# Two-layer conditioned backbone with recurrent, masked and differential attention plus feed-forward

A Trainium2 kernel in Tile, and a series of changes to it. Each change is traced through the code, then its result is given.

The kernel carries 640 columns (512 plus 128) of a 1,024-feature activation, as eight 128-partition slices, through two layers that each end in a gated feed-forward network. Large projections split weights and activations into a high F32R part and a remainder, and `proj` sums three matmul products in PSUM; ScalarE (for odd slices in `HNorm.done`, VectorE) makes the high part while VectorE or GpSimd subtracts. Each `ada_chunk` call fills four of the 48 columns of `ada[l]`, and each `ada_gain` call turns eight of them into scales in `gsc`; twelve of the twenty chunks listed in `ADA` run in `dense_b`, the other eight inside the first `ffn`. Rotating tile pools such as `TT`, `U`, `WR` and `WS` hold the buffers. Semaphores are derived from the tile accesses in code order, while `tc.cur_priority` steers the choice among ready instructions.

## The inputs

The reference program's inputs, by name, type and shape:

~~~text
x_prompt: float32 [1, 128, 1024]
x_sample: float32 [1, 512, 1024]
c: float32 [1, 1024]
cache_na_k: float32 [1, 1, 128, 8, 64]
cache_na_v: float32 [1, 1, 128, 8, 64]
state_rwkv: float32 [1, 1, 2, 8, 64, 64]
cache_diff_k: float32 [1, 1, 128, 8, 128]
cache_diff_v: float32 [1, 1, 128, 8, 128]
c_ctx: float32 [1024]
w_ada: float32 [2, 1024, 6144]
b_ada: float32 [2, 6144]
norm_mix: float32 [2, 1024]
norm_ffn: float32 [2, 1024]
norm_final: float32 [1024]
w_in_even: float32 [1, 1024, 3328]
w_out_even: float32 [1, 1024, 1024]
na_rpb: float32 [1, 8, 15, 31]
rw_mu: float32 [1, 2, 1792]
rw_w0: float32 [1, 2, 512]
rw_w2: float32 [1, 2, 64, 512]
rw_a0: float32 [1, 2, 512]
rw_a2: float32 [1, 2, 64, 512]
rw_kk: float32 [1, 512]
rw_ka: float32 [1, 512]
rw_bonus: float32 [1, 2, 8, 64]
rw_g2: float32 [1, 128, 512]
rw_lnw: float32 [1, 512]
rw_lnb: float32 [1, 512]
w_qkv_diff: float32 [1, 1024, 3072]
w_out_diff: float32 [1, 1024, 1024]
diff_lam_q: float32 [1, 2, 64]
diff_lam_k: float32 [1, 2, 64]
diff_subln: float32 [1, 128]
ffn_w1: float32 [2, 1024, 2816]
ffn_w3: float32 [2, 1024, 2816]
ffn_w2: float32 [2, 2816, 1024]
~~~

## The kernel

This version passes the check below. Parts that the changes do not touch are left out, as marked.

~~~python
import math
from contextlib import ExitStack
import numpy as np
import concourse.bass as bass
import concourse.tile as tile
from concourse import mybir
from concourse._compat import with_exitstack
F32 = mybir.dt.float32
F32R = mybir.dt.float32r
I32 = mybir.dt.int32
AF = mybir.ActivationFunctionType
ALU = mybir.AluOpType
AX = mybir.AxisListType
PSUM = bass.MemoryType.PSUM
P = 128
D = 1024
KT = D // P
TS = 512
TP = 128
T = TS + TP
HT = T // 2
GW = 64
NFF = 22
HFF = NFF // 2
NCH = T // 64
LAST = 3
NTN = 8
NTD = 8
NWS = 3
NADA = 12
LB = 1
LC = 1
WMAX = KT * P
NEG = -1.0e30
NORM_EPS = 1e-6
GN_EPS = 64e-5
LAM_INIT = 0.8 - 0.6 * math.exp(-0.3 * 1)
CDEC = math.exp(-0.5)
RPW = 64
NA_TILES = ((0, 2), (0, 3), (1, 3), (2, 2))
NA_KIND = (0, 1, 1, 2)
NA_COFF = (16, 0, 0, 0)
NA_MW = (256, 384, 256)
NA_MO = (0, 256, 640)
ADA = [(0, n) for n in range(4, 12)] + [(1, n) for n in range(12)]
SMALL = {}
_o = 0
for _n, _w in (("norm", 40), ("bada", 96), ("mu", 28), ("w0", 8), ("a0", 8), ("kk", 4), ("ka", 4),
# ... lines 49 to 51 left out
NSMALL = _o
CONST = {}
# ... lines 54 to 58 left out
NCONST = _o
NKEEP = CONST["ind8"][0]
def bc(ap, pos, n):
    l = [list(x) for x in ap.ap]
    l.insert(pos, [0, n])
    return bass.AP(ap.tensor, ap.offset, l)
@with_exitstack
def tile_backbone(ctx: ExitStack, tc: tile.TileContext, I, O, stop=99):
    nc = tc.nc
    V, A, G, PE, SY = nc.vector, nc.scalar, nc.gpsimd, nc.tensor, nc.sync
    const = ctx.enter_context(tc.tile_pool(name="const", bufs=1))
    SM = ctx.enter_context(tc.tile_pool(name="SM", bufs=4))
    uid = [0]
    def nm(s):
        uid[0] += 1
        return f"{s}{uid[0]}"
    cur = {"lo": V}
    def unit(shape, dt=F32, name="u"):
        return cur["u"].tile(shape, dt, tag="u", name=nm(name))
    def tmp(shape, dt=F32, name="t", pool=None):
        return (pool or cur["t"]).tile(shape, dt, tag="t", name=nm(name))
    def dbg(name, ap):
        if name in O:
            SY.dma_start(O[name], ap)
    small = const.tile([P, NSMALL], F32, name="small")
    SY.dma_start(small, I["small"])
    cst = const.tile([P, NKEEP], F32, name="cst")
    SY.dma_start(cst, I["const"][:, 0:NKEEP])
    def sv(n):
        o, w = SMALL[n]
        return small[:, o:o + w]
    def cv(n):
        o, w = CONST[n]
        return cst[:, o:o + w] if o < NKEEP else cur["cst"][:, o - NKEEP:o - NKEEP + w]
    ident, e0, gm = cv("ident"), cv("e0"), cv("gm")
    ones32 = const.tile([P, 32], F32, name="ones32")
    G.memset(ones32, 1.0)
    ada = [const.tile([P, 48, 2], F32, name="ada0"), const.tile([P, 48, 2], F32, name="ada1")]
    gsc = const.tile([P, 4, KT, 2], F32, name="gsc")
    def ps1(pool, name="ps"):
        return pool.tile([P, 512], F32, tag="ps", name=nm(name))
    def ps2(pool, name="pp"):
        return pool.tile([P, 2, 512], F32, tag="pp", name=nm(name))
    def pair(pool, name="pr"):
        return [ps1(pool, name), ps1(pool, name)]
    def hv(ap, h):
        return ap[:, HT * h:HT * h + HT]
    cs = const.tile([P, KT, 32], F32, name="cs")
    G.memset(cs, 0.0)
    A.activation(cs[:, :, 0:2], sv("c").rearrange("p (k s) -> p k s", s=2), AF.Silu)
    def ada_chunk(l, n, pool, tp=None):
        wts = []
        for k in range(KT):
            w = tmp([P, 512], name="wa", pool=tp)
            SY.dma_start(w, I["w_ada"][l, n, :, k, :])
            wts.append(w)
        pa, pt = (ps1(pool, "pa"), ps1(pool, "pt")) if pool is not None else psum("s")
        for hi in range(2):
            for g in range(4):
                k = g + 4 * hi
                PE.matmul(pa[32 * g:32 * g + 32, :], lhsT=cs[:, k, :], rhs=wts[k],
                          start=hi == 0, stop=hi == 1, skip_group_check=True)
        sb = tmp([P, 512], name="adas", pool=tp)
        A.copy(sb, pa)
        for j in range(4):
            PE.transpose(pt[:, 128 * j:128 * j + 128], sb[:, 128 * j:128 * j + 128], ident)
        V.tensor_reduce(out=ada[l][:, 4 * n:4 * n + 4, :],
                        in_=pt.rearrange("p (j g m) -> p j m g", j=4, g=4)[:, :, 0:2, :], axis=AX.X, op=ALU.add)
        b = sv("bada")[:, 48 * l + 4 * n:48 * l + 4 * n + 4]
        V.tensor_tensor(ada[l][:, 4 * n:4 * n + 4, :], ada[l][:, 4 * n:4 * n + 4, :], bc(b, 2, 2), ALU.add)
    def ada_gain(l, which):
        i = 2 * l + which
        g = sv("norm")[:, 8 * i:8 * i + 8]
        V.scalar_tensor_tensor(out=gsc[:, i], in0=ada[l][:, 24 * which + 8:24 * which + 16, :], scalar=1.0,
                               in1=bc(g, 2, 2), op0=ALU.add, op1=ALU.mult)
    def rsqrt4(pss, eps, scale, floor=None, np_=P, ng=4, pool=None):
        pool = pool or SM
        m = pool.tile([P, 160], F32, tag="rm", name=nm("rm"), bufs=1)[0:np_]
        if floor is not None:
            V.tensor_scalar_max(m, pss, floor)
        else:
            V.tensor_scalar(m, pss, scale, eps, op0=ALU.mult, op1=ALU.add)
        s = pool.tile([P, 160], F32, tag="rs", name=nm("rs"), bufs=1)[0:np_]
        V.tensor_scalar(s.bitcast(I32), m.bitcast(I32), -0.5, float(0x5F3759DF), op0=ALU.mult, op1=ALU.add)
        t = pool.tile([P, 160], F32, tag="rt", name=nm("rt"), bufs=1)[0:np_]
        for _ in range(3):
            V.tensor_tensor(t, s, s, ALU.mult)
            V.scalar_tensor_tensor(out=t, in0=t, scalar=-0.5, in1=m, op0=ALU.mult, op1=ALU.mult)
            V.scalar_tensor_tensor(out=s, in0=t, scalar=1.5, in1=s, op0=ALU.add, op1=ALU.mult)
        r4 = (tmp([P, T], name="r4").rearrange("p (a b) -> p a b", a=4) if pool is not SM else
              SM.tile([P, 4, 160], F32, tag="r4", name=nm("r4"), bufs=1))[0:np_, 0:ng]
        V.tensor_tensor(r4, bc(s, 1, ng), bc(gm[0:np_, 0:ng], 2, 160), ALU.mult)
        return r4.rearrange("p a b -> p (a b)")
    def norm_apply(xs, pr, i, shift):
        hh, hl = [], []
        for u in range(KT // 2):
            a = unit([P, 2, T], F32R, "hh")
            b = unit([P, 2, T], F32R, "hl")
            for j in range(2):
                k = 2 * u + j
                t = tmp([P, T], name="xn")
                V.tensor_tensor(t.rearrange("p (h n) -> p h n", h=2), xs[k].rearrange("p (h n) -> p h n", h=2),
                                pr[:, :, 0:HT], ALU.mult)
                hf = tmp([P, T], name="hf")
                for s, (c0, c1) in enumerate(((0, TS), (TS, T))):
                    A.activation(hf[:, c0:c1], t[:, c0:c1], AF.Identity, scale=gsc[:, i, k, s:s + 1],
                                 bias=shift[:, k, s:s + 1])
                A.copy(a[:, j], hf)
                V.tensor_sub(b[:, j], hf, a[:, j])
                hh.append(a[:, j])
                hl.append(b[:, j])
        return hh, hl
    AHEAD = [0]
    lo_turn = [0]
    fill = [None]
    class later:
        def __enter__(self):
            if fill[0] is not None:
                self.at = tc.cur_priority
                tc.cur_priority = fill[0]
        def __exit__(self, *a):
            if fill[0] is not None:
                fill[0] = tc.cur_priority
                tc.cur_priority = self.at
    def load_w(src, kn, cols):
        at = tc.cur_priority
        tc.cur_priority = max(0, at - AHEAD[0])
        raw = cur["wr"].tile([P, kn * cols], F32, tag="wr", name=nm("wr"))
        n = kn * cols
        SY.dma_start(raw[:, 0:n], src)
        wh = cur["ws"].tile([P, kn * cols], F32R, tag="wh", name=nm("wh"))
        wl = cur["ws"].tile([P, kn * cols], F32R, tag="wl", name=nm("wl"))
        A.copy(wh[:, 0:n], raw[:, 0:n])
        eng = (V, G)[lo_turn[0] % 2] if cur.get("alt") else cur["lo"]
        lo_turn[0] += 1
        eng.tensor_tensor(wl[:, 0:n], raw[:, 0:n], wh[:, 0:n], ALU.subtract)
        tc.cur_priority = at
        return (wh[:, 0:n].rearrange("p (k c) -> p k c", k=kn), wl[:, 0:n].rearrange("p (k c) -> p k c", k=kn))
    def psum(tag):
        if tag in "at":
            return [cur["p"].tile([P, 512], F32, tag=tag, name=nm("ps")) for _ in range(2)]
        pr = cur["p"].tile([P, 2, 512], F32, tag=tag, name=nm("pp"))
        return [pr[:, 0], pr[:, 1]]
    def one(tag="t"):
        return cur["p"].tile([P, 512], F32, tag=tag, name=nm("ps"))
    rot = [0]
    def turn():
        rot[0] += 1
        return "sast"[rot[0] % 4]
    def proj(ws, hh, hl, pp, halves=(0, 1)):
        kn = len(hh)
        wk = [(wh[:, j, :], wl[:, j, :]) for wh, wl in ws for j in range(wh.shape[1])]
        for h in halves:
            for k, (wh, wl) in enumerate(wk):
                for wi, (wt, ht) in enumerate(((wh, hh[k]), (wh, hl[k]), (wl, hh[k]))):
                    with later():
                        PE.matmul(pp[h][:, 0:HT], lhsT=wt, rhs=ht[:, HT * h:HT * h + HT],
                                  start=k == 0 and wi == 0, stop=k == kn - 1 and wi == 2)
        return pp
    def resid(xk, pp, gate, m, halves=(0, 1), nx=None):
        for h in halves:
            for s, (c0, c1) in enumerate(((0, TS), (TS, T))):
                a, b = max(c0, HT * h), min(c1, HT * h + HT)
                if a < b:
                    V.scalar_tensor_tensor(out=xk[:, a:b], in0=pp[h][:, a - HT * h:b - HT * h], scalar=gate[:, m, s:s + 1],
                                           in1=xk[:, a:b], op0=ALU.mult, op1=ALU.add)
            if nx is not None:
                nx.add(m, h)
    def split(src):
        hs, ls = [], []
        for i, t in enumerate(src):
# ... lines 230 to 233 left out
            V.tensor_sub(b[:, i % 2], t, a[:, i % 2])
            hs.append(a[:, i % 2])
            ls.append(b[:, i % 2])
        return hs, ls
    class Norm:
        def __init__(self, xs):
            self.xs, self.acc, self.n = xs, {}, {0: 0, 1: 0}
        def add(self, k, h):
            x = self.xs[k][:, HT * h:HT * h + HT]
            if self.n[h] == 0:
                self.acc[h] = cur["ac"].tile([P, HT], F32, tag="acc", name=nm("acc"))
                A.activation(self.acc[h], x, AF.Square)
            else:
                sq = tmp([P, HT], name="sq")
                A.activation(sq, x, AF.Square)
                (G if cur["alt"] else V).tensor_tensor(self.acc[h], self.acc[h], sq, ALU.add)
            self.n[h] += 1
        def rms(self, h):
            assert self.n[h] == KT
            acc = self.acc[h]
            pss = one()
            for j in range(2):
                PE.matmul(pss[32 * j:32 * j + 32, 0:160], lhsT=ones32, rhs=acc[:, 160 * j:160 * j + 160],
                          start=True, stop=True, skip_group_check=True)
            r2 = rsqrt4(pss[0:64, 0:160], NORM_EPS, 1.0 / D, np_=64, ng=2)
            pr = one()
            PE.matmul(pr[:, 0:HT], lhsT=e0[0:64], rhs=r2, start=True, stop=True)
            return pr[:, 0:HT]
    class HNorm(Norm):
        def __init__(self, xs, i, shift):
            super().__init__(xs)
            self.i, self.shift, self.hh, self.hl = i, shift, [], []
        def done(self, h):
            pr = self.rms(h)
            c = slice(HT * h, HT * h + HT)
            for k in range(KT):
                if h == 0:
                    if k % 2 == 0:
                        a, b = unit([P, 2, T], F32R, "hh"), unit([P, 2, T], F32R, "hl")
                    self.hh.append(a[:, k % 2])
                    self.hl.append(b[:, k % 2])
                th = tmp([P, 2, HT], name="xn")
                t, hf = th[:, 0], th[:, 1]
                V.tensor_tensor(t, self.xs[k][:, c], pr, ALU.mult)
                for s, (c0, c1) in enumerate(((0, TS), (TS, T))):
                    b0, b1 = max(c0, HT * h) - HT * h, min(c1, HT * h + HT) - HT * h
                    if b0 < b1:
                        A.activation(hf[:, b0:b1], t[:, b0:b1], AF.Identity, scale=gsc[:, self.i, k, s:s + 1],
                                     bias=self.shift[:, k, s:s + 1])
                if k % 2:
                    V.tensor_copy(self.hh[k][:, c], hf)
                else:
                    A.copy(self.hh[k][:, c], hf)
                (G if k % 2 else V).tensor_tensor(self.hl[k][:, c], hf, self.hh[k][:, c], ALU.subtract)
    def load_x(pool=None):
        xs = []
        for u in range(KT // 2):
            x = unit([P, 2, T], name="x") if pool is None else pool.tile([P, 2, T], F32, tag="x", name=nm("x"))
            SY.dma_start(x, I["xT"][:, 2 * u:2 * u + 2, :])
            xs += [x[:, 0], x[:, 1]]
        return xs
    def sumsq(xs):
        acc = tmp([P, T], name="acc")
        for k in range(KT):
            if k == 0:
                A.activation(acc, xs[k], AF.Square)
            else:
                sq = tmp([P, T], name="sq")
                A.activation(sq, xs[k], AF.Square)
                V.tensor_tensor(acc, acc, sq, ALU.add)
        return acc
    def norm_bcast(acc, pp):
        pss = ps2(pp, "pss")
        for j in range(4):
            PE.matmul(pss[32 * j:32 * j + 32, 0, 0:160], lhsT=ones32, rhs=acc[:, 160 * j:160 * j + 160],
                      start=True, stop=True, skip_group_check=True)
        r4 = rsqrt4(pss[:, 0, 0:160], NORM_EPS, 1.0 / D)
        pr = ps2(pp, "pr")
        for h in range(2):
            PE.matmul(pr[:, h, 0:HT], lhsT=e0, rhs=r4[:, HT * h:HT * h + HT], start=True, stop=True)
        return pr
    def ffn(l, hh, hl, xs, nx, extra=None):
        gate = ada[l][:, 40:48, :]
        with tc.tile_pool(name=f"xf{l}", bufs=6, reuse_waits="tile") as X:
            for half in range(2):
                gh, gl = [], []
                for f in range(HFF):
                    ft = half * HFF + f
                    if extra is not None:
                        extra(ft)
                    p1 = proj([load_w(I["w1"][l, ft], KT, 128)], hh, hl, psum("s"))
                    p3 = proj([load_w(I["w3"][l, ft], KT, 128)], hh, hl, psum("at"[f % 2]))
                    s1 = tmp([P, T], name="s1")
                    if f % 2 == 0:
                        ga = X.tile([P, 2, T], F32R, tag="g", name=nm("gh"))
                        gb = unit([P, 2, T], F32R, "gl")
                    for h in range(2):
                        A.activation(hv(s1, h), p1[h][:, 0:HT], AF.Silu)
                        V.tensor_tensor(hv(s1, h), hv(s1, h), p3[h][:, 0:HT], ALU.mult)
                    A.copy(ga[:, f % 2], s1)
                    V.tensor_sub(gb[:, f % 2], s1, ga[:, f % 2])
                    gh.append(ga[:, f % 2])
                    gl.append(gb[:, f % 2])
                def down(m, halves):
                    w2 = I["w2"][l, half, m]
                    pm = proj([load_w(w2[:, 0:6 * P], 6, 128), load_w(w2[:, 6 * P:], HFF - 6, 128)], gh, gl, psum(turn()),
                              halves)
                    resid(xs[m], pm, gate, m, halves, nx if half == 1 else None)
                if half == 0:
                    for m in range(KT):
                        down(m, (0, 1))
            for m in range(KT - LAST):
                down(m, (0, 1))
            cur["alt"] = True
            for h in range(2):
                for m in range(KT - LAST, KT):
                    down(m, (h,))
                nx.done(h)
            cur["alt"] = False
    du = tc.dram_tile([4, 4, P, T], F32, name="du")
    dn = tc.dram_tile([3, 4, P, T], F32, name="dn")
    do = tc.dram_tile([8, P, T], F32, name="do")
    def rpool(st, name, bufs, **kw):
        return st.enter_context(tc.tile_pool(name=name, bufs=bufs, side="right", reuse_waits="tile", **kw))
    def lpool(st, name, bufs, **kw):
        return st.enter_context(tc.tile_pool(name=name, bufs=bufs, reuse_waits="tile", **kw))
    def prio(n):
        tc.cur_priority = n
    with tc.tile_pool(name="c0", bufs=1) as c0:
        rst = ExitStack()
        UA = rpool(rst, "UA", 8)
        cur["u"] = UA
        with ExitStack() as st:
# ... lines 367 to 370 left out
            WA = lpool(st, "WAi", 18)
# ... lines 372 to 379 left out
        cur["cst"] = c0.tile([P, NCONST - NKEEP], F32, name="cst2")
# ... lines 381 to 383 left out
        muc = c0.tile([P, 14], F32, name="muc")
        V.tensor_tensor(muc, mu[:, 0], mu[:, 1], ALU.add)
        V.tensor_scalar(muc, muc, -1.0, 1.0, op0=ALU.mult, op1=ALU.add)
        w0h = c0.tile([P, 8], F32, name="w0h")
        V.tensor_scalar_mul(w0h, sv("w0"), 0.5)
        a0h = c0.tile([P, 8], F32, name="a0h")
        V.tensor_scalar_mul(a0h, sv("a0"), 0.5)
        kac = c0.tile([P, 4], F32, name="kac")
        V.tensor_scalar(kac, sv("ka"), -1.0, 1.0, op0=ALU.mult, op1=ALU.add)
        w2a2 = c0.tile([P, 2, 512], F32, name="w2a2")
        SY.dma_start(w2a2, I["w2a2"])
        g2 = c0.tile([P, 512], F32, name="g2")
        SY.dma_start(g2, I["g2"])
        zt = c0.tile([P, T], F32, name="zt")
        G.memset(zt, 1.0)
        G.memset(zt.rearrange("p (c t) -> p c t", t=64)[:, :, 0], 0.0)
        lora = c0.tile([P, T], F32, name="lora")
        glo = c0.tile([P, T], F32, name="glo")
        lst = ExitStack()
        R = lpool(lst, "rw", 1)
        TE = lpool(lst, "TE", 4)
        TM = lpool(lst, "TM", 2)
        TG = lpool(lst, "TG", 3)
# ... lines 407 to 412 left out
        RS = rpool(rst, "RSa", 1)
        def halves(src):
            return [load_w(src[:, 512 * i:512 * i + 512], 4, 128) for i in range(2)]
        def half_proj(ws, h):
            ps = ps1(pp, "pj")
            k = 0
# ... lines 419 to 464 left out
        def rv_proj(i, t0, p):
            rv = tmp([P, T], name="rv")
            yield from rw_proj(t0 + p, rv)
            G.dma_start(du[i, p], rv)
        def g_proj():
            yield from rw_proj(13, glo)
            A.activation(glo, glo, AF.Tanh, scale=0.5)
            V.tensor_scalar(glo, glo, 0.5, 0.5, op0=ALU.mult, op1=ALU.add)
# ... lines 473 to 483 left out
        def proj_units():
            seq = [(g_proj,), (kkrv_proj, 1), (kkrv_proj, 2), (kkrv_proj, 3)]
            seq += [(qk_proj, w, p) for p in range(4) for w in range(3)]
            for f_, *args in seq:
                yield from f_(*args)
        def run(gen):
            for _ in gen:
                pass
# ... lines 492 to 503 left out
        def c64(ap):
            return ap.rearrange("p (c t) -> p c t", t=64)
        def role(tag, shape, bufs):
            return R.tile(shape, F32, tag=tag, name=nm(tag), bufs=bufs)
        alt = [None]
        def role2(p, tag, shape, bufs):
            return R.tile(shape, F32, tag=tag, name=nm(tag), bufs=bufs)
        def cps(tag, bufs):
            return qc.tile([P, 512], F32, tag=tag, name=nm(tag), bufs=bufs)
# ... lines 513 to 517 left out
        BXB = 3
        mk = cv("mk")
        HS = [slice(0, 64), slice(64, 128)]
        OWN = HS
        OTH = [HS[1], HS[0]]
        St = [[c0.tile([P, 2, P], F32, name=nm("S")) for _ in range(2)] for _ in range(2)]
# ... lines 524 to 526 left out
        def chunk(d, i):
            return i if d == 0 else (i + 2) % NCH
# ... lines 529 to 630 left out
        def mid(p, x):
            Am, scr2 = x["Am"], x["scr2"]
            SY.dma_start(St[0][0], I["s0"][:, p].rearrange("d k v -> k d v"))
            MT = role("MT", [P, 2, NCH, 64], 1)
            UV = {}
# ... lines 636 to 652 left out
            AXV = role("BX", [P, NCH, P], BXB)
# ... lines 654 to 668 left out
            MF = tmp([P, 2 * NCH, 32], name="MF", pool=TM)
            MTv = MT.rearrange("p h c t -> p (h c) t")
            FR = [slice(0, 32), slice(64, 96)]
            GR = [slice(32, 64), slice(96, 128)]
# ... lines 673 to 757 left out
            def gps():
                return [cps("c", 2), cps("c", 2)]
# ... lines 760 to 796 left out
        def open_b():
            rst.close()
            N = rpool(rst, "na", 1)
            TN = rpool(rst, "TN", NTN)
            TD = rpool(rst, "TD", NTD)
# ... lines 802 to 804 left out
        def dense_b(N, TN, TD, qn, qa):
            nam = N.tile([P, 896], F32, name="nam")
            SY.dma_start(nam, I["na_mask"])
            z128 = N.tile([P, P], F32, name="z128")
            G.memset(z128, 0.0)
            def softmax_rows(sps, bm, n):
                s = tmp([P, 512], name="s", pool=TN)
                mx = SM.tile([P, 2], F32, tag="mx", name=nm("mx"), bufs=8)
                V.tensor_tensor_reduce(out=s[:, 0:n], in0=sps, in1=bm, scale=-0.125, scalar=1.0e38, op0=ALU.add,
                                       op1=ALU.min, accum_out=mx[:, 0:1])
                sm = SM.tile([P, 2], F32, tag="sm", name=nm("sm"), bufs=8)
# ... lines 816 to 826 left out
            def na_pair(p):
                q, k, vf = [N.tile([P, T], F32, tag=f"nqk{i}", name=nm("nqk"), bufs=2) for i in range(3)]
                for i, x in enumerate((q, k, vf)):
                    SY.dma_start(x, dn[i, p])
                vv = N.tile([P, 6, P], F32, tag="nv", name=nm("nv"), bufs=2)
# ... lines 832 to 838 left out
                ck = N.tile([P, P], F32, tag="nck", name=nm("nck"), bufs=2)
# ... lines 840 to 842 left out
                for hh_ in range(2):
                    h = 2 * p + hh_
                    bt = N.tile([P, 8, 48], F32, tag="bt", name=nm("bt"))
# ... lines 846 to 848 left out
                    for kd in range(3):
                        nk = NA_MW[kd]
                        bm = N.tile([P, 128 + nk], F32, tag=f"bm{kd}{hh_}", name=nm("bm"), bufs=1)
# ... lines 852 to 858 left out
                def stage_a(b):
                    out = []
                    if b < 4:
                        t0, nt = NA_TILES[b]
                        nk = 128 * nt
                    for hh_ in range(2):
                        hs = slice(64 * hh_, 64 * hh_ + 64)
                        sp = ps1(qn, "sna")
                        qs = q[hs, 128 * b:128 * b + 128]
                        if b < 4:
                            PE.matmul(sp[:, 0:128], lhsT=qs, rhs=ck[hs, :], start=True, stop=True)
                            PE.matmul(sp[:, 128:128 + nk], lhsT=qs, rhs=k[hs, 128 * t0:128 * t0 + nk], start=True, stop=True)
                            out.append(softmax_rows(sp[:, 0:128 + nk], bms[hh_][NA_KIND[b]], 128 + nk))
                        else:
                            PE.matmul(sp[:, 0:128], lhsT=qs, rhs=k[hs, TS:T], start=True, stop=True)
                            out.append(softmax_rows(sp[:, 0:128], z128, 128))
                    return out
                def stage_b(b, ss):
                    sts = [turn_rows(*x) for x in ss]
                    if b < 4:
                        t0, nt = NA_TILES[b]
                    vi = [0] + [1 + t0 + i for i in range(nt)] if b < 4 else [5]
                    po = ps1(qn, "po")
                    for i, v_ in enumerate(vi):
                        for hh_ in range(2):
                            hs = slice(64 * hh_, 64 * hh_ + 64)
                            PE.matmul(po[hs, 0:128], lhsT=vv[:, v_, hs], rhs=sts[hh_][:, 128 * i:128 * i + 128],
                                      start=i == 0, stop=i == len(vi) - 1, skip_group_check=True)
                    A.copy(ot[:, 128 * b:128 * b + 128], po[:, 0:128])
                def end():
                    SY.dma_start(do[p], ot)
                return stage_a, stage_b, end
            prev = None
            for p in range(4):
                sa, sb, end = na_pair(p)
                for b in range(5):
                    x = sa(b)
                    if prev is not None:
                        prev[0](*prev[1:3])
                        if prev[3]:
                            prev[3]()
                    prev = (sb, b, x, end if b == 4 else None)
                    if 5 * p + b < NADA:
                        ada_chunk(*ADA[5 * p + b], qa, tp=TD)
            prev[0](*prev[1:3])
            prev[3]()
        def base(p):
            return 1000000 + 100000 * p
        prio(100000)
        cur["lo"] = G
        fill[0] = 5000000
        run(proj_units())
        low, fill[0] = fill[0], None
        cur["lo"] = V
        prio(base(0) - 50000)
        nxt = prep(0)
        prio(base(0) - 30000)
        mid(0, nxt)
        pools = open_b()
# ... lines 918 to 920 left out
        for p in range(4):
            now = nxt
            if p < 3:
                prio(base(p) + 50000)
                nxt = prep(p + 1)
            prio(base(p))
            chain(p, now)
            if p < 3:
                prio(base(p + 1) - 30000)
                mid(p + 1, nxt)
        prio(end)
        dbg("d_ona", do[1])
        dbg("d_orw", do[5])
        rst.close()
        lst.close()
        if stop <= 3:
            return
        ada_gain(0, 1)
        prio(3000000)
    cur["t"] = ctx.enter_context(tc.tile_pool(name="TT", bufs=4))
    cur["wr"] = ctx.enter_context(tc.tile_pool(name="WR", bufs=2))
    cur["ws"] = ctx.enter_context(tc.tile_pool(name="WS", bufs=3))
    XP = ctx.enter_context(tc.tile_pool(name="XP", bufs=4))
    cur["u"] = ctx.enter_context(tc.tile_pool(name="U", bufs=14))
    cur["ac"] = ctx.enter_context(tc.tile_pool(name="AC", bufs=2))
    cur["alt"] = False
    PP = ctx.enter_context(tc.tile_pool(name="PP", bufs=1, space=PSUM))
    class Bufs:
        def tile(self, shape, dt, tag, name):
            return PP.tile(shape, dt, tag=tag, name=name, bufs=2)
    cur["p"] = Bufs()
    def w_out_tail(src, xs, gate, oh, ol, nx, name):
        with tc.tile_pool(name=name, bufs=8, reuse_waits="tile") as wp:
            ws = []
            for m in range(0, KT, 2):
                raw = cur["wr"].tile([P, KT * P], F32, tag="wr", name=nm("wr"))
                SY.dma_start(raw.rearrange("p (m c) -> p m c", m=2), src[m:m + 2, :, 512:1024].rearrange("m p c -> p m c"))
                wh = wp.tile([P, KT * P], F32R, tag="wb", name=nm("wh"))
                wl = wp.tile([P, KT * P], F32R, tag="wb", name=nm("wl"))
                A.copy(wh, raw)
                (G if m % 4 else V).tensor_tensor(wl, raw, wh, ALU.subtract)
                for j in range(2):
                    ws.append([x[:, 512 * j:512 * j + 512].rearrange("p (k c) -> p k c", k=4) for x in (wh, wl)])
            cur["alt"] = True
            for h in range(2):
                for m in range(KT):
                    pm = proj([ws[m]], oh, ol, psum(turn()), (h,))
                    resid(xs[m], pm, gate, m, (h,), nx)
                nx.done(h)
            cur["alt"] = False
    AHEAD[0] = 600
    xs = load_x(XP)
    oh, ol = [], []
    for p in range(8):
        t = tmp([P, T], name="o")
# ... lines 976 to 979 left out
        V.tensor_sub(b[:, p % 2], t, a[:, p % 2])
        oh.append(a[:, p % 2])
        ol.append(b[:, p % 2])
    gate = ada[0][:, 16:24, :]
    for m in range(KT):
        pm = proj([load_w(I["w_out0"][m][:, 0:512], 4, 128)], oh[0:4], ol[0:4], psum(turn()))
        resid(xs[m], pm, gate, m)
    nx = HNorm(xs, 1, ada[0][:, 24:32, :])
    w_out_tail(I["w_out0"], xs, gate, oh[4:], ol[4:], nx, "wb0")
    hh, hl = nx.hh, nx.hl
    del oh, ol, a, b
    dbg("d_x1", xs[3])
    if stop <= 4:
        return
    nx = HNorm(xs, 2, ada[1][:, 0:8, :])
    with tc.tile_pool(name="TF", bufs=9, reuse_waits="tile") as TF:
        def more(f):
            todo = ADA[NADA:]
            if f % 2 == 0 and f // 2 < len(todo):
                ada_chunk(*todo[f // 2], None, tp=TF)
            if f == NFF - 1:
                ada_gain(1, 0)
                ada_gain(1, 1)
        ffn(0, hh, hl, xs, nx, more)
    hh, hl = nx.hh, nx.hl
    dbg("d_x2", xs[3])
    if stop <= 5:
        return
    prio(4000000)
    with tc.tile_pool(name="c1", bufs=1, reuse_waits="tile") as c1, tc.tile_pool(name="VT", bufs=2, reuse_waits="tile") as VT, \
            tc.tile_pool(name="m1", bufs=2, reuse_waits="tile") as m1, \
            tc.tile_pool(name="TA", bufs=5, reuse_waits="tile") as TA:
        subs = c1.tile([P, 1], F32, name="subs")
        V.tensor_scalar_mul(subs, sv("sub"), 1.0 - LAM_INIT)
        nlam = c1.tile([P, 1], F32, name="nlam")
        rope = c1.tile([P, 2, TS], F32, name="rope")
# ... lines 1016 to 1020 left out
        ls = c1.tile([P, 2], F32, name="ls")
# ... lines 1022 to 1026 left out
        def v_pair(p, tags):
            src = I["w_v1"][:, 2048 * p:2048 * p + 2048]
            ws = [load_w(src[:, 1024 * i:1024 * i + 1024], 4, 256) for i in range(2)]
            vt = VT.tile([P, 5, 256], F32, tag="v", name=nm("vt"))
            pp = None
            for i in range(5):
                if i % 2 == 0:
                    pp = one(tags)
                acc = pp[:, 256 * (i % 2):256 * (i % 2) + 256]
                for k in range(KT):
                    wh, wl = ws[k // 4]
                    for wi, (wt, ht) in enumerate(((wh, hh[k]), (wh, hl[k]), (wl, hh[k]))):
                        with later():
                            PE.matmul(acc, lhsT=ht[:, 128 * i:128 * i + 128], rhs=wt[:, k % 4, :],
                                      start=k == 0 and wi == 0, stop=k == KT - 1 and wi == 2, skip_group_check=True)
                A.copy(vt[:, i], acc)
            SY.dma_start(O["df_v"][:, 256 * p:256 * p + 256], vt[:, 4])
            return vt
        def qk_head(h, tags):
            res = []
            for which in range(2):
                pj = proj([load_w(I["w_qk1"][8 * which + h], KT, 128)], hh, hl, psum(tags[which]))
                t = tmp([P, T], name="qk")
                for hf in range(2):
                    A.activation(hv(t, hf), pj[hf][:, 0:HT], AF.Copy, scale=0.125 if which == 0 else 1.0)
                if which == 1:
                    SY.dma_start(O["df_kT"][h], t[:, TS:T])
                sw = tmp([P, TS], name="sw")
                V.stream_shuffle(out=sw, in_=t[:, 0:TS], mask=swp)
                G.tensor_tensor(sw, sw, rope[:, 1], ALU.mult)
                V.tensor_tensor(t[:, 0:TS], t[:, 0:TS], rope[:, 0], ALU.mult)
                V.tensor_tensor(t[:, 0:TS], t[:, 0:TS], sw, ALU.add)
                if which == 0:
                    qs = [m1.tile([P, T], F32R, tag=f"q{s}", name=nm("q")) for s in range(2)]
                    for s in range(2):
                        a, b = slice(64 * s, 64 * s + 64), slice(64 - 64 * s, 128 - 64 * s)
                        A.copy(qs[s][a], t[a])
                        V.tensor_sub(qs[s][b], t[a], qs[s][a])
                    res.append(qs)
                else:
                    ks = [m1.tile([P, P + T], F32R, tag=f"k{s}", name=nm("k")) for s in range(3)]
                    ck = tmp([P, P], name="ck", pool=TA)
                    SY.dma_start(ck, I["df_ckT"][h])
                    for src, c0 in ((ck, 0), (t, P)):
                        n = src.shape[-1]
                        cs_ = slice(c0, c0 + n)
                        for s in range(2):
                            a, b = slice(64 * s, 64 * s + 64), slice(64 - 64 * s, 128 - 64 * s)
                            A.copy(ks[s][a, cs_], src[a])
                            A.copy(ks[s][b, cs_], src[a])
                            V.tensor_sub(ks[2][a, cs_], src[a], ks[s][a, cs_])
                    res.append(ks)
            cvh = m1.tile([P, P], F32, tag="cvh", name=nm("cvh"))
            SY.dma_start(cvh, I["df_cv"][:, 128 * h:128 * h + 128])
            return res + [cvh]
        def attend(h, oa, ob, q, k, cvh, vt):
            od = TA.tile([P, T], F32, tag="od", name=nm("od"), bufs=2)
            fv = slice(128 * (h % 2), 128 * (h % 2) + 128)
            def stage_a(qt):
                sample = qt < 4
                n = T if sample else P
                es, sms = [], []
                for s in range(2):
                    a = slice(64 * s, 64 * s + 64)
                    qc = slice(128 * qt, 128 * qt + 128)
                    sp = cur["p"].tile([P, 2, 512], F32, tag="s", name=nm("sd"))
                    parts = ((0, 0, HT), (1, HT, HT)) if sample else ((0, P + TS, P),)
                    for bk, k0, w_ in parts:
                        PE.matmul(sp[:, bk, 0:w_], lhsT=q[s][:, qc], rhs=k[s][:, k0:k0 + w_], start=True, stop=False)
                    for bk, k0, w_ in parts:
                        PE.matmul(sp[:, bk, 0:w_], lhsT=q[s][a, qc], rhs=k[2][a, k0:k0 + w_], start=False, stop=True)
                    e = tmp([P, T], name="e", pool=TA)
                    mx = SM.tile([P, 1], F32, tag="mx", name=nm("mx"), bufs=8)
                    sm = SM.tile([P, 1], F32, tag="sm", name=nm("sm"), bufs=8)
                    if sample:
                        src = sp[:, :, 0:HT]
                        ev = e.rearrange("p (h n) -> p h n", h=2)
                    else:
                        src = sp[:, 0, 0:P]
                        ev = e[:, 0:P]
                    V.tensor_reduce(out=mx, in_=src, axis=AX.XY if sample else AX.X, op=ALU.max, negate=True)
                    A.activation(ev, src, AF.Exp, bias=mx, accum_out=sm)
                    es.append(e)
                    sms.append(sm)
                rs = TA.tile([P, 2], F32, tag="rs2", name=nm("rs"), bufs=8)
                V.reciprocal(rs[:, 0:1], sms[0])
                V.reciprocal(rs[:, 1:2], sms[1])
                V.tensor_scalar(rs[:, 1:2], rs[:, 1:2], nlam, sms[0], op0=ALU.mult, op1=ALU.mult)
                dg = TA.tile([P, P], F32, tag="dg", name=nm("dg"), bufs=3)
                G.tensor_scalar_mul(dg, ident, rs[:, 0:1])
                e = es[0]
                V.scalar_tensor_tensor(out=e[:, 0:n], in0=es[1][:, 0:n], scalar=rs[:, 1:2], in1=e[:, 0:n],
                                       op0=ALU.mult, op1=ALU.add)
                return e, dg, n
            def stage_b(qt, e, dg, n):
                at = tmp([P, T], name="at", pool=TA)
                for b0 in range(0, n // P, 4):
                    nb = min(4, n // P - b0)
                    pt = one()
                    for i in range(nb):
                        PE.matmul(pt[:, P * i:P * i + P], lhsT=e[:, P * (b0 + i):P * (b0 + i) + P], rhs=dg,
                                  start=True, stop=True)
                    A.copy(at[:, P * b0:P * (b0 + nb)], pt[:, 0:P * nb])
                return at
            def stage_c(qt, at):
                vsrc = ([cvh] + [vt[:, i, fv] for i in range(4)]) if qt < 4 else [vt[:, 4, fv]]
                po = one()
                for i, v_ in enumerate(vsrc):
                    PE.matmul(po[:, 0:P], lhsT=v_, rhs=at[:, P * i:P * i + P], start=i == 0, stop=i == len(vsrc) - 1)
                A.copy(od[:, P * qt:P * qt + P], po[:, 0:P])
            order = (0, 1, 2, 3, 4)
            sa, sb = {}, {}
            for i in range(len(order) + 2):
                if i < 5:
                    sa[i] = stage_a(order[i])
                if 0 <= i - LB < 5:
                    sb[i - LB] = stage_b(order[i - LB], *sa.pop(i - LB))
                if 0 <= i - LC < 5:
                    stage_c(order[i - LC], sb.pop(i - LC))
            pn = one()
            for hf in range(2):
                sq = TA.tile([P, HT], F32, tag="osq", name=nm("osq"), bufs=1)
                A.activation(sq, hv(od, hf), AF.Square)
                for j in range(2):
                    PE.matmul(pn[64 * hf + 32 * j:64 * hf + 32 * j + 32, 0:160], lhsT=ones32, rhs=sq[:, 160 * j:160 * j + 160],
                              start=True, stop=True, skip_group_check=True)
            r4 = rsqrt4(pn[:, 0:160], NORM_EPS, 1.0 / 128.0)
            for hf in range(2):
                pr = one()
                PE.matmul(pr[:, 0:HT], lhsT=e0, rhs=hv(r4, hf), start=True, stop=True)
                V.scalar_tensor_tensor(out=hv(od, hf), in0=hv(od, hf), scalar=subs[:, 0:1], in1=pr[:, 0:HT],
                                       op0=ALU.mult, op1=ALU.mult)
                A.copy(hv(oa, hf), hv(od, hf))
                V.tensor_sub(hv(ob, hf), hv(od, hf), hv(oa, hf))
            if h == 1:
                dbg("d_od", od)
        oh, ol = [], []
        AHEAD[0] = 0
        nxt = [qk_head(0, "as"), v_pair(0, "t")]
        low = 8000000
        for h in range(8):
            qk = nxt[0]
            if h % 2 == 0:
                vt = nxt[1]
            prio(4200000 + 10000 * h)
            fill[0] = low
            if h < 7:
                nxt = [qk_head(h + 1, "aa"), nxt[1]]
                if h % 2 == 1:
                    nxt[1] = v_pair(h // 2 + 1, "a")
            if h >= 5:
                for m in range(*((0, 3), (3, 5), (5, 8))[h - 5]):
                    pm = proj([load_w(I["w_out1"][m][:, 0:512], 4, 128)], oh[0:4], ol[0:4], psum("a"))
                    resid(xs[m], pm, ada[1][:, 16:24, :], m)
            low = fill[0]
            fill[0] = None
            if h % 2 == 0:
                a, b = unit([P, 2, T], F32R, "oh"), unit([P, 2, T], F32R, "ol")
            oh.append(a[:, h % 2])
            ol.append(b[:, h % 2])
            attend(h, oh[h], ol[h], *qk, vt)
        del hh, hl, vt, qk, nxt
    prio(low)
    AHEAD[0] = 600
    nx = HNorm(xs, 3, ada[1][:, 24:32, :])
    w_out_tail(I["w_out1"], xs, ada[1][:, 16:24, :], oh[4:], ol[4:], nx, "wb1")
    hh, hl = nx.hh, nx.hl
    del oh, ol, a, b
    dbg("d_x3", xs[3])
    if stop <= 6:
        return
    class Last(Norm):
        def done(self, h):
            pr = self.rms(h)
            c = slice(HT * h, HT * h + HT)
            for k in range(KT):
                y = tmp([P, HT], name="y")
                V.scalar_tensor_tensor(out=y, in0=xs[k][:, c], scalar=sv("norm")[:, 32 + k:33 + k], in1=pr,
                                       op0=ALU.mult, op1=ALU.mult)
                SY.dma_start(O["yT"][k][:, c], y)
    ffn(1, hh, hl, xs, Last(xs))
    dbg("d_x4", xs[3])
def _cm(a):
    return a.reshape(8, GW, -1).transpose(1, 0, 2).reshape(TS, -1)
def _uncm(a):
    return a.reshape(GW, 8, -1).transpose(1, 0, 2).reshape(TS, -1)
def _wpack(w, cols):
    k, n = w.shape
    return np.ascontiguousarray(w.reshape(k // P, P, n // cols, cols).transpose(2, 1, 0, 3).reshape(n // cols, P, -1))
def _vpack(w, g):
    k, n = w.shape
    w = w.reshape(KT, P, n).transpose(1, 0, 2)
    return np.concatenate([w[:, :, c:c + g].reshape(P, -1) for c in range(0, n, g)], -1)
def _vec(v):
    v = v.reshape(-1, v.shape[-1])
    return v.reshape(v.shape[0], -1, P).transpose(2, 0, 1).reshape(P, -1)
def _consts():
# ... lines 1224 to 1263 left out
    eye = np.tile(np.eye(32, dtype=f).reshape(1, -1), (P, 1))
# ... lines 1265 to 1271 left out
    def put(n, a):
        b, w = SMALL[n]
        sm[:, b:b + w] = a
# ... lines 1275 to 1317 left out
OUTS = {"yT": (KT, P, T), "na_kT": (4, P, P), "na_vT": (4, P, P), "st": (2, 8, 64, 64), "df_kT": (8, P, P), "df_v": (P, 1024)}
# ... lines 1319 to 1328 left out
def kernel(**inputs):
# ... lines 1330 to 1334 left out
    for n, a in arrs.items():
        arrays[f"in_{n}"] = a
        I[n] = nc.dram_tensor(f"in_{n}", a.shape, mybir.dt.from_np(a.dtype), kind="ExternalInput").ap()
    for n, s in OUTS.items():
        O[n] = nc.dram_tensor(f"out_{n}", s, F32, kind="ExternalOutput").ap()
# ... lines 1340 to 1344 left out
~~~

## The check

Each version is built for the chip and then run in the instruction-level simulator with its race detector on. The run must end, and the outputs must be finite and agree with the reference within bounds. A version can fail by a data race (a PSUM bank conflict among them), a semaphore race, a deadlock, NaN or inf, wrong values, a read of memory that it has not written, or a refusal by the build. The simulator fills memory that was never written with NaN and refuses most reads of bytes that still belong to an earlier tile. Tile gives a tile its slot at its first write; tiles of one tag take their slots in the order in which the code first writes them, while other ready work may be reordered; a deadlock over slots is found when the kernel is built.

## Change 1, to the kernel above

This one passes the check and is taken as given; a later change starts from it.

~~~diff
--- before.py
+++ after.py
@@ -169,7 +169,6 @@
                 hl.append(b[:, j])
         return hh, hl
     AHEAD = [0]
-    lo_turn = [0]
     fill = [None]
     class later:
         def __enter__(self):
@@ -189,9 +188,7 @@
         wh = cur["ws"].tile([P, kn * cols], F32R, tag="wh", name=nm("wh"))
         wl = cur["ws"].tile([P, kn * cols], F32R, tag="wl", name=nm("wl"))
         A.copy(wh[:, 0:n], raw[:, 0:n])
-        eng = (V, G)[lo_turn[0] % 2] if cur.get("alt") else cur["lo"]
-        lo_turn[0] += 1
-        eng.tensor_tensor(wl[:, 0:n], raw[:, 0:n], wh[:, 0:n], ALU.subtract)
+        cur["lo"].tensor_tensor(wl[:, 0:n], raw[:, 0:n], wh[:, 0:n], ALU.subtract)
         tc.cur_priority = at
         return (wh[:, 0:n].rearrange("p (k c) -> p k c", k=kn), wl[:, 0:n].rearrange("p (k c) -> p k c", k=kn))
     def psum(tag):
@@ -244,9 +241,9 @@
                 self.acc[h] = cur["ac"].tile([P, HT], F32, tag="acc", name=nm("acc"))
                 A.activation(self.acc[h], x, AF.Square)
             else:
-                sq = tmp([P, HT], name="sq")
+                sq = tmp([P, T], name="sq")[:, 0:HT]
                 A.activation(sq, x, AF.Square)
-                (G if cur["alt"] else V).tensor_tensor(self.acc[h], self.acc[h], sq, ALU.add)
+                V.tensor_tensor(self.acc[h], self.acc[h], sq, ALU.add)
             self.n[h] += 1
         def rms(self, h):
             assert self.n[h] == KT
~~~

## Change 2, to the kernel above

~~~diff
--- before.py
+++ after.py
@@ -319,8 +319,6 @@
                 gh, gl = [], []
                 for f in range(HFF):
                     ft = half * HFF + f
-                    if extra is not None:
-                        extra(ft)
                     p1 = proj([load_w(I["w1"][l, ft], KT, 128)], hh, hl, psum("s"))
                     p3 = proj([load_w(I["w3"][l, ft], KT, 128)], hh, hl, psum("at"[f % 2]))
                     s1 = tmp([P, T], name="s1")
@@ -344,12 +342,10 @@
                         down(m, (0, 1))
             for m in range(KT - LAST):
                 down(m, (0, 1))
-            cur["alt"] = True
             for h in range(2):
                 for m in range(KT - LAST, KT):
                     down(m, (h,))
                 nx.done(h)
-            cur["alt"] = False
     du = tc.dram_tile([4, 4, P, T], F32, name="du")
     dn = tc.dram_tile([3, 4, P, T], F32, name="dn")
     do = tc.dram_tile([8, P, T], F32, name="do")
~~~

The change removes the `extra(ft)` call from `ffn`, along with the two settings of `cur["alt"]` around its last loop. Two things are to be checked: whether all of `ada[1]` and `gsc` that later code reads is written before those reads, and whether `load_w` and `Norm.add` order their accesses to `wl` and `acc` correctly with `cur["alt"]` left `False`.

`ADA` has 20 entries. `dense_b` runs the first 12: `(0, 4)` to `(0, 11)` and `(1, 0)` to `(1, 3)`, which fill columns 0 to 15 of `ada[1]`. `more` holds the other eight chunks and both `ada_gain(1, 0)` and `ada_gain(1, 1)`. It still reaches `ffn` as `extra`, but `ffn` now calls it nowhere, so those writes of `gsc[:, 2]` and `gsc[:, 3]` never happen. At the end of `ffn(0, ...)`, `nx.done(0)` has `self.i` equal to 2, and its first activation takes `scale=gsc[:, self.i, k, s:s + 1]` with `k` and `s` both 0. Its bias column is written; its scale is not.

Columns 16 to 31 and 40 to 47 of `ada[1]`, also never written, are a second fault. Their readers in layer 1 need the `hh` that this activation feeds, so `gsc` is met first.

With `cur["alt"]` false, `load_w` takes `cur["lo"]`, which is `V`, and `Norm.add` takes `V`. The subtraction still waits for `raw` and `wh`, and each add for its square and the write of `acc` before it. That place holds; the read of `gsc` does not.

Verdict: it reads memory that it has not written, or goes out of bounds.

Result: the version read memory that it had not written, or went out of bounds.

~~~text
RuntimeError: Attempt to read data for sbuf tensor gsc_69 (id: 11) accessed memory that's uninitialized
~~~

## Change 3, on top of change 1

~~~diff
--- before.py
+++ after.py
@@ -23,11 +23,10 @@
 NFF = 22
 HFF = NFF // 2
 NCH = T // 64
-LAST = 3
+LAST = 4
 NTN = 8
 NTD = 8
 NWS = 3
-NADA = 12
 LB = 1
 LC = 1
 WMAX = KT * P
@@ -42,7 +41,6 @@
 NA_COFF = (16, 0, 0, 0)
 NA_MW = (256, 384, 256)
 NA_MO = (0, 256, 640)
-ADA = [(0, n) for n in range(4, 12)] + [(1, n) for n in range(12)]
 SMALL = {}
 _o = 0
 for _n, _w in (("norm", 40), ("bada", 96), ("mu", 28), ("w0", 8), ("a0", 8), ("kk", 4), ("ka", 4),
@@ -107,12 +105,12 @@
     G.memset(cs, 0.0)
     A.activation(cs[:, :, 0:2], sv("c").rearrange("p (k s) -> p k s", s=2), AF.Silu)
     def ada_chunk(l, n, pool, tp=None):
+        pa = ps1(pool, "pa")
         wts = []
         for k in range(KT):
             w = tmp([P, 512], name="wa", pool=tp)
             SY.dma_start(w, I["w_ada"][l, n, :, k, :])
             wts.append(w)
-        pa, pt = (ps1(pool, "pa"), ps1(pool, "pt")) if pool is not None else psum("s")
         for hi in range(2):
             for g in range(4):
                 k = g + 4 * hi
@@ -120,6 +118,7 @@
                           start=hi == 0, stop=hi == 1, skip_group_check=True)
         sb = tmp([P, 512], name="adas", pool=tp)
         A.copy(sb, pa)
+        pt = ps1(pool, "pt")
         for j in range(4):
             PE.transpose(pt[:, 128 * j:128 * j + 128], sb[:, 128 * j:128 * j + 128], ident)
         V.tensor_reduce(out=ada[l][:, 4 * n:4 * n + 4, :],
@@ -885,6 +884,7 @@
                 def end():
                     SY.dma_start(do[p], ot)
                 return stage_a, stage_b, end
+            todo = [(0, n) for n in range(4, 12)] + [(1, n) for n in range(12)]
             prev = None
             for p in range(4):
                 sa, sb, end = na_pair(p)
@@ -895,8 +895,7 @@
                         if prev[3]:
                             prev[3]()
                     prev = (sb, b, x, end if b == 4 else None)
-                    if 5 * p + b < NADA:
-                        ada_chunk(*ADA[5 * p + b], qa, tp=TD)
+                    ada_chunk(*todo[5 * p + b], qa, tp=TD)
             prev[0](*prev[1:3])
             prev[3]()
         def base(p):
@@ -933,8 +932,10 @@
         if stop <= 3:
             return
         ada_gain(0, 1)
+        ada_gain(1, 0)
+        ada_gain(1, 1)
         prio(3000000)
-    cur["t"] = ctx.enter_context(tc.tile_pool(name="TT", bufs=4))
+    cur["t"] = ctx.enter_context(tc.tile_pool(name="TT", bufs=5))
     cur["wr"] = ctx.enter_context(tc.tile_pool(name="WR", bufs=2))
     cur["ws"] = ctx.enter_context(tc.tile_pool(name="WS", bufs=3))
     XP = ctx.enter_context(tc.tile_pool(name="XP", bufs=4))
@@ -989,15 +990,7 @@
     if stop <= 4:
         return
     nx = HNorm(xs, 2, ada[1][:, 0:8, :])
-    with tc.tile_pool(name="TF", bufs=9, reuse_waits="tile") as TF:
-        def more(f):
-            todo = ADA[NADA:]
-            if f % 2 == 0 and f // 2 < len(todo):
-                ada_chunk(*todo[f // 2], None, tp=TF)
-            if f == NFF - 1:
-                ada_gain(1, 0)
-                ada_gain(1, 1)
-        ffn(0, hh, hl, xs, nx, more)
+    ffn(0, hh, hl, xs, nx)
     hh, hl = nx.hh, nx.hl
     dbg("d_x2", xs[3])
     if stop <= 5:
@@ -1077,7 +1070,7 @@
             SY.dma_start(cvh, I["df_cv"][:, 128 * h:128 * h + 128])
             return res + [cvh]
         def attend(h, oa, ob, q, k, cvh, vt):
-            od = TA.tile([P, T], F32, tag="od", name=nm("od"), bufs=2)
+            od = tmp([P, T], name="od")
             fv = slice(128 * (h % 2), 128 * (h % 2) + 128)
             def stage_a(qt):
                 sample = qt < 4
@@ -1140,13 +1133,12 @@
                     sb[i - LB] = stage_b(order[i - LB], *sa.pop(i - LB))
                 if 0 <= i - LC < 5:
                     stage_c(order[i - LC], sb.pop(i - LC))
+            sq = tmp([P, T], name="osq")
+            A.activation(sq, od, AF.Square)
             pn = one()
-            for hf in range(2):
-                sq = TA.tile([P, HT], F32, tag="osq", name=nm("osq"), bufs=1)
-                A.activation(sq, hv(od, hf), AF.Square)
-                for j in range(2):
-                    PE.matmul(pn[64 * hf + 32 * j:64 * hf + 32 * j + 32, 0:160], lhsT=ones32, rhs=sq[:, 160 * j:160 * j + 160],
-                              start=True, stop=True, skip_group_check=True)
+            for j in range(4):
+                PE.matmul(pn[32 * j:32 * j + 32, 0:160], lhsT=ones32, rhs=sq[:, 160 * j:160 * j + 160],
+                          start=True, stop=True, skip_group_check=True)
             r4 = rsqrt4(pn[:, 0:160], NORM_EPS, 1.0 / 128.0)
             for hf in range(2):
                 pr = one()
~~~

The change runs all twenty `ada_chunk` calls in `dense_b`, sets `LAST` to 4 and `TT` to five buffers, and moves `od` and its square into `TT`. Two things are to be checked: whether `od` can hold a `t` slot through `attend` without a cyclic wait among that tag's tiles, and whether `todo` covers every part of `ada` that `ada_gain` and later code read.

`od` takes its slot at the first `A.copy` of `stage_c`, and its last access stands inside `attend`. In code order the neighbouring `t` tiles are `qk` and `sw`, twice each, in `qk_head(h + 1, "aa")`, all of whose accesses stand before `attend(h, ...)`; then come `od` and `osq`. `e` and `at` use `TA`, and `r4` uses `SM`. So at most two of five slots, those of `od` and `osq`, belong to tiles with accesses still ahead. Every slot wait points to an earlier line, so no circle forms. Five copies of 128 columns fill the 640 that `osq` squares.

`5 * p + b` runs from 0 to 19, and `todo` has 8 + 12 = 20 entries. Chunk `n` writes columns 4n to 4n + 3, giving `ada[0]` columns 16 to 47 and `ada[1]` all 48. `ada_gain(1, 0)` reads 8 to 15, from entries 10 and 11; `ada_gain(1, 1)` reads 32 to 39, from entries 16 and 17. Both follow `ada_gain(0, 1)`, which already depends on `dense_b`'s chunks. The gates at 16 and 40, the shifts at 24 and, in `ada[1]`, the shift at 0 are covered too.

Verdict: it passes the check.

Result: the version passed the check.

## Change 4, to the kernel above

~~~diff
--- before.py
+++ after.py
@@ -997,10 +997,9 @@
             todo = ADA[NADA:]
             if f % 2 == 0 and f // 2 < len(todo):
                 ada_chunk(*todo[f // 2], None, tp=TF)
-            if f == NFF - 1:
-                ada_gain(1, 0)
-                ada_gain(1, 1)
         ffn(0, hh, hl, xs, nx, more)
+        ada_gain(1, 0)
+        ada_gain(1, 1)
     hh, hl = nx.hh, nx.hl
     dbg("d_x2", xs[3])
     if stop <= 5:
~~~

The change moves `ada_gain(1, 0)` and `ada_gain(1, 1)` out of `more` to just after the `ffn(0, ...)` call. Two things are to be checked: whether `gsc[:, 2]` is written before `HNorm.done` reads it for `nx`, and whether the `ada[1]` columns that both `ada_gain` calls read are written by `ada_chunk` before them.

`ada_gain(l, which)` writes `gsc[:, 2 * l + which]`, so `ada_gain(1, 0)` is the call for `gsc[:, 2]`. It now stands after `ffn(0, hh, hl, xs, nx, more)`. The last loop of `ffn` calls `nx.done(h)` for both halves, and this `nx` is `HNorm(xs, 2, ada[1][:, 0:8, :])`. `done` passes `scale=gsc[:, self.i, k, s:s + 1]` to 8 activations for half 0, whose 320 columns all belong to `s` 0, and to 16 for half 1. All 24 reads come before the write in code order. Dependencies follow that order, so the write can be made to wait for the reads, never the reads for the write. The first activation, with `k` and `s` both 0, takes a scale that has not been written.

`more` still runs chunks `(1, 4)` to `(1, 11)` at `f` = 0, 2, ..., 14. `ada_gain(1, 0)` reads columns 8 to 15, from chunks 2 and 3 of `dense_b`; `ada_gain(1, 1)` reads 32 to 39, from chunks 8 and 9 at `f` = 8 and 10. Those inputs are in time. The kernel breaks at `gsc[:, 2]`.

Verdict: it reads memory that it has not written, or goes out of bounds.

Result: the version read memory that it had not written, or went out of bounds.

~~~text
RuntimeError: Attempt to read data for sbuf tensor gsc_69 (id: 11) accessed memory that's uninitialized
~~~

## Change 5, on top of change 3

~~~diff
--- before.py
+++ after.py
@@ -268,19 +268,16 @@
                         a, b = unit([P, 2, T], F32R, "hh"), unit([P, 2, T], F32R, "hl")
                     self.hh.append(a[:, k % 2])
                     self.hl.append(b[:, k % 2])
-                th = tmp([P, 2, HT], name="xn")
-                t, hf = th[:, 0], th[:, 1]
+                t = tmp([P, T], name="xn")[:, 0:HT]
                 V.tensor_tensor(t, self.xs[k][:, c], pr, ALU.mult)
+                hf = tmp([P, T], name="hf")[:, 0:HT]
                 for s, (c0, c1) in enumerate(((0, TS), (TS, T))):
                     b0, b1 = max(c0, HT * h) - HT * h, min(c1, HT * h + HT) - HT * h
                     if b0 < b1:
                         A.activation(hf[:, b0:b1], t[:, b0:b1], AF.Identity, scale=gsc[:, self.i, k, s:s + 1],
                                      bias=self.shift[:, k, s:s + 1])
-                if k % 2:
-                    V.tensor_copy(self.hh[k][:, c], hf)
-                else:
-                    A.copy(self.hh[k][:, c], hf)
-                (G if k % 2 else V).tensor_tensor(self.hl[k][:, c], hf, self.hh[k][:, c], ALU.subtract)
+                A.copy(self.hh[k][:, c], hf)
+                V.tensor_sub(self.hl[k][:, c], hf, self.hh[k][:, c])
     def load_x(pool=None):
         xs = []
         for u in range(KT // 2):
@@ -308,15 +305,13 @@
         for h in range(2):
             PE.matmul(pr[:, h, 0:HT], lhsT=e0, rhs=r4[:, HT * h:HT * h + HT], start=True, stop=True)
         return pr
-    def ffn(l, hh, hl, xs, nx, extra=None):
+    def ffn(l, hh, hl, xs, nx):
         gate = ada[l][:, 40:48, :]
         with tc.tile_pool(name=f"xf{l}", bufs=6, reuse_waits="tile") as X:
             for half in range(2):
                 gh, gl = [], []
                 for f in range(HFF):
                     ft = half * HFF + f
-                    if extra is not None:
-                        extra(ft)
                     p1 = proj([load_w(I["w1"][l, ft], KT, 128)], hh, hl, psum("s"))
                     p3 = proj([load_w(I["w3"][l, ft], KT, 128)], hh, hl, psum("at"[f % 2]))
                     s1 = tmp([P, T], name="s1")
@@ -340,12 +335,10 @@
                         down(m, (0, 1))
             for m in range(KT - LAST):
                 down(m, (0, 1))
-            cur["alt"] = True
             for h in range(2):
                 for m in range(KT - LAST, KT):
                     down(m, (h,))
                 nx.done(h)
-            cur["alt"] = False
     du = tc.dram_tile([4, 4, P, T], F32, name="du")
     dn = tc.dram_tile([3, 4, P, T], F32, name="dn")
     do = tc.dram_tile([8, P, T], F32, name="do")
@@ -941,31 +934,17 @@
     XP = ctx.enter_context(tc.tile_pool(name="XP", bufs=4))
     cur["u"] = ctx.enter_context(tc.tile_pool(name="U", bufs=14))
     cur["ac"] = ctx.enter_context(tc.tile_pool(name="AC", bufs=2))
-    cur["alt"] = False
     PP = ctx.enter_context(tc.tile_pool(name="PP", bufs=1, space=PSUM))
     class Bufs:
         def tile(self, shape, dt, tag, name):
             return PP.tile(shape, dt, tag=tag, name=name, bufs=2)
     cur["p"] = Bufs()
-    def w_out_tail(src, xs, gate, oh, ol, nx, name):
-        with tc.tile_pool(name=name, bufs=8, reuse_waits="tile") as wp:
-            ws = []
-            for m in range(0, KT, 2):
-                raw = cur["wr"].tile([P, KT * P], F32, tag="wr", name=nm("wr"))
-                SY.dma_start(raw.rearrange("p (m c) -> p m c", m=2), src[m:m + 2, :, 512:1024].rearrange("m p c -> p m c"))
-                wh = wp.tile([P, KT * P], F32R, tag="wb", name=nm("wh"))
-                wl = wp.tile([P, KT * P], F32R, tag="wb", name=nm("wl"))
-                A.copy(wh, raw)
-                (G if m % 4 else V).tensor_tensor(wl, raw, wh, ALU.subtract)
-                for j in range(2):
-                    ws.append([x[:, 512 * j:512 * j + 512].rearrange("p (k c) -> p k c", k=4) for x in (wh, wl)])
-            cur["alt"] = True
-            for h in range(2):
-                for m in range(KT):
-                    pm = proj([ws[m]], oh, ol, psum(turn()), (h,))
-                    resid(xs[m], pm, gate, m, (h,), nx)
-                nx.done(h)
-            cur["alt"] = False
+    def w_out(src, xs, gate, oh, ol):
+        def go(q, halves, m, nx=None):
+            pm = proj([load_w(src[m][:, 512 * q:512 * q + 512], 4, 128)], oh[4 * q:4 * q + 4], ol[4 * q:4 * q + 4],
+                      psum(turn()), halves)
+            resid(xs[m], pm, gate, m, halves, nx)
+        return go
     AHEAD[0] = 600
     xs = load_x(XP)
     oh, ol = [], []
@@ -978,14 +957,16 @@
         V.tensor_sub(b[:, p % 2], t, a[:, p % 2])
         oh.append(a[:, p % 2])
         ol.append(b[:, p % 2])
-    gate = ada[0][:, 16:24, :]
+    wo = w_out(I["w_out0"], xs, ada[0][:, 16:24, :], oh, ol)
     for m in range(KT):
-        pm = proj([load_w(I["w_out0"][m][:, 0:512], 4, 128)], oh[0:4], ol[0:4], psum(turn()))
-        resid(xs[m], pm, gate, m)
+        wo(0, (0, 1), m)
     nx = HNorm(xs, 1, ada[0][:, 24:32, :])
-    w_out_tail(I["w_out0"], xs, gate, oh[4:], ol[4:], nx, "wb0")
+    for h in range(2):
+        for m in range(KT):
+            wo(1, (h,), m, nx)
+        nx.done(h)
     hh, hl = nx.hh, nx.hl
-    del oh, ol, a, b
+    del oh, ol, a, b, wo
     dbg("d_x1", xs[3])
     if stop <= 4:
         return
@@ -1150,6 +1131,7 @@
             if h == 1:
                 dbg("d_od", od)
         oh, ol = [], []
+        wo = w_out(I["w_out1"], xs, ada[1][:, 16:24, :], oh, ol)
         AHEAD[0] = 0
         nxt = [qk_head(0, "as"), v_pair(0, "t")]
         low = 8000000
@@ -1175,12 +1157,15 @@
             ol.append(b[:, h % 2])
             attend(h, oh[h], ol[h], *qk, vt)
         del hh, hl, vt, qk, nxt
-    prio(low)
-    AHEAD[0] = 600
-    nx = HNorm(xs, 3, ada[1][:, 24:32, :])
-    w_out_tail(I["w_out1"], xs, ada[1][:, 16:24, :], oh[4:], ol[4:], nx, "wb1")
-    hh, hl = nx.hh, nx.hl
-    del oh, ol, a, b
+        prio(low)
+        AHEAD[0] = 600
+        nx = HNorm(xs, 3, ada[1][:, 24:32, :])
+        for h in range(2):
+            for m in range(KT):
+                wo(1, (h,), m, nx)
+            nx.done(h)
+        hh, hl = nx.hh, nx.hl
+        del oh, ol, a, b
     dbg("d_x3", xs[3])
     if stop <= 6:
         return
@@ -1189,7 +1174,7 @@
             pr = self.rms(h)
             c = slice(HT * h, HT * h + HT)
             for k in range(KT):
-                y = tmp([P, HT], name="y")
+                y = tmp([P, T], name="y")[:, 0:HT]
                 V.scalar_tensor_tensor(out=y, in0=xs[k][:, c], scalar=sv("norm")[:, 32 + k:33 + k], in1=pr,
                                        op0=ALU.mult, op1=ALU.mult)
                 SY.dma_start(O["yT"][k][:, c], y)
~~~

The change replaces `w_out_tail` with `w_out`, which reloads weights per half, splits `xn` and `hf` into two `TT` tiles, and drops `cur["alt"]`. Two things are to be checked: whether the 14 slots of `U` suffice for `HNorm.done`'s `hh` and `hl` while `wo` still needs `oh[4:]` and `ol[4:]`, and whether five `TT` slots serve `sq`, `xn` and `hf` without a cyclic wait.

`oh` and `ol` are eight slices each, two to a tile, so they hold 8 of `U`'s 14 slots. `oh[0:4]` and `ol[0:4]` are last read by `wo(0, (0, 1), m)`, or in layer 1 by the `h >= 5` projections. When `nx.done(0)` writes eight tiles for `hh` and `hl`, only the four tiles of `oh[4:]` and `ol[4:]` still have reads ahead: 4 + 8 = 12. Layer 1's old `hh` and `hl` are last read in the `qk_head` call at `h` = 6. Release follows accesses, so the lists that `wo` references hold no slot.

In code order `sq` is alone between its square and its add. In `done`, `t` lives until the activations and `hf` until `V.tensor_sub`, so two of five `TT` slots are live, and every wait points to an earlier line. `hf` is filled: columns 0 to 319 for half 0, then 0 to 191 and 192 to 319 for half 1. Each `wo` needs one `wh` and one `wl` of three slots. `load_w` takes `cur["lo"]` and `Norm.add` takes `V`, so neither needs `cur["alt"]`.

Verdict: it passes the check.

Result: the version passed the check.
